# A change to a kernel

A Trainium2 kernel in raw Bass. Each change is traced through the code before it is run; then its result is given, and at the end why.

## The inputs

From the reference program:

~~~python
D_MODEL = 1024
BATCH = 1
SEQ = 256
DEPTH = 2
DEC_BATCH = 8
DEC_SEQ = 1
PAST_LEN = 256
PAGE_SIZE = 128
S5_WIDTH = D_MODEL // 4
S5_GROUP = 16
S5_GROUPS = S5_WIDTH // S5_GROUP
S5_STATE = 64
SB_HEADS = 4
SB_HEAD_DIM = 64
SB_WIDTH = SB_HEADS * SB_HEAD_DIM
SB_BLOCK = 128
SB_BIAS_INIT = -7.0
RET_WIDTH = D_MODEL - S5_WIDTH - SB_WIDTH
RET_HEADS = 4
RET_DV = RET_WIDTH // RET_HEADS
RET_DK = RET_DV // 2
RET_QK = RET_HEADS * RET_DK
RET_CHUNK = 128
ROPE_BASE = 10000.0
D_FF = 2816
CONV_W = 3
LN_EPS = 1e-5
RMS_EPS = 1e-6
ALPHA = (2.0 * DEPTH) ** 0.25
BETA = (8.0 * DEPTH) ** -0.25
SPLITS = [S5_WIDTH, SB_WIDTH, SB_WIDTH, SB_WIDTH, RET_QK, RET_QK, RET_WIDTH, RET_WIDTH]
D_IN = sum(SPLITS)
kernel_name = "hybrid_s5_stickbreak_retention_convffn_step"
F32 = jnp.float32
~~~

The reference program's inputs, by name, type and shape:

~~~text
x_prompt: float32 [1, 256, 1024]
x_sample: float32 [8, 1, 1024]
cache_k: float32 [2, 20, 128, 4, 64]
cache_v: float32 [2, 20, 128, 4, 64]
state_s5_re: float32 [2, 8, 16, 64]
state_s5_im: float32 [2, 8, 16, 64]
state_ret: float32 [2, 8, 4, 64, 128]
state_conv: float32 [2, 8, 2, 5632]
page_table: int32 [8, 2]
ln_in_g: float32 [1024]
ln_in_b: float32 [1024]
w_in: float32 [2, 1024, 2560]
s5_lambda_re: float32 [2, 16, 64]
s5_lambda_im: float32 [2, 16, 64]
s5_log_step: float32 [2, 16]
s5_b_re: float32 [2, 16, 64, 16]
s5_b_im: float32 [2, 16, 64, 16]
s5_c_re: float32 [2, 16, 16, 64]
s5_c_im: float32 [2, 16, 16, 64]
s5_d: float32 [2, 256]
s5_w_glu: float32 [2, 256, 256]
norm_a_g: float32 [2, 256]
norm_b_g: float32 [2, 256]
sb_logit_bias: float32 [2, 4]
ret_gn_g: float32 [2, 512]
ret_gn_b: float32 [2, 512]
w_out: float32 [2, 1024, 1024]
ln1_g: float32 [2, 1024]
ln1_b: float32 [2, 1024]
ffn_w_up: float32 [2, 1024, 5632]
ffn_conv_w: float32 [2, 3, 5632]
ffn_conv_b: float32 [2, 5632]
ffn_w_down: float32 [2, 2816, 1024]
ln2_g: float32 [2, 1024]
ln2_b: float32 [2, 1024]
~~~

## The kernel

This version passes the check below. Parts that the changes do not touch are left out, as marked.

~~~python
import math
from contextlib import ExitStack
import numpy as np
import concourse.bass as bass
from concourse import mybir
F32 = mybir.dt.float32
F32R = mybir.dt.float32r
ALU = mybir.AluOpType
ACT = mybir.ActivationFunctionType
P = 128
SEQ, NS = 256, 8
T = SEQ + NS
DEPTH, D_MODEL, D_FF = 2, 1024, 2816
KT = D_MODEL // P
FT = D_FF // P
HEADS, DH, DV = 4, 64, 128
PAGES, PAGE, POOL = 2, 128, 20
ALPHA = (2.0 * DEPTH) ** 0.25
# ... lines 19 to 22 left out
U, QB_, KB, VB_, QC, KC, VC, GC = 0, 2, 4, 6, 8, 10, 12, 16
N_IN, N_OUT, N_UP = 20, KT, 2 * FT
N_DOWN = KT * FT // 8
UNITS = N_IN + N_OUT + N_UP + N_DOWN
RING = 5
RAW, RAW_UP = 3, 2
RAWS = [RAW, RAW_UP, RAW, RAW_UP]
GB = T + 2
UP = N_IN + N_OUT
SPLIT = [i for i in range(N_IN, UNITS) if not UP <= i < UP + RAW_UP]
SPLITS = len(SPLIT)
# ... lines 34 to 50 stand in the diff
for _n, _w in PER.items():
    COL[_n] = _at
    _at += _w
PER_LAYER = _at - 2 * KT
N_VEC = 2 * KT + DEPTH * PER_LAYER
CONSTS = ["mean_v", "mean_d", "ident", "tri", "ones", "mask", "mean_w"]
# ... lines 57 to 64 left out
def hybrid_step(nc, A, O):
    with ExitStack() as ctx:
        sems = {}
        def S(name):
            if name not in sems:
                sems[name] = ctx.enter_context(nc.semaphore(name))
            return sems[name]
# ... lines 72 to 81 left out
        hb = at("hb", [P, N_IN, T])
# ... lines 83 to 90 left out
        VBC = at("VBC", [P, NS, DV])
# ... lines 92 to 104 left out
        ring = at("ring", [P, RING, 8, P])
# ... lines 106 to 135 left out
        sq2 = at("sq2", [P, 2, T])
        sg = sq2
        rs2 = at("rs2", [P, T])
        lnr = at("lnr", [P, T])
        sqt = at("sqt", [P, 3, T])
        acc = at("acc", [P, 2, T])
        rms2 = at("rms2", [P, 2, T], over=("sqt", 0))
        ysb = at("ysb", [P, 2, 256], over=("sqt", 0))
        sqa = at("sqa", [P, 2, T], over=("acc", 0))
# ... lines 145 to 161 left out
        gcol = at("gcol", [P, RAW, 2])
# ... lines 163 to 166 left out
        ps = ctx.enter_context(nc.psum_tensor("ps", [P, 8, 512], F32))
        def pv(L, name, i=0, n=1):
            c = L * PER_LAYER + COL[name] + i
            return vec[:, c:c + n]
        PER_LN = {"lnc": 1, "lnd": KT, "lnsq": KT, "lnmean": 1, "lnvar": 1, "lnmu2": 1,
                  "lnv": 1, "lnln": 1, "lnr": 1, "xn": KT, "zg": KT, "nmr": 1}
        def needq(eng, name, q, k):
            eng.wait_ge(S(name), q * PER_LN[name] + k)
# ... lines 175 to 179 left out
            def did(self, ins, name=None):
                name = name or self.own
                ins.then_inc(S(name), 1)
                self.n[name] = self.n.get(name, 0) + 1
                self.last = (name, self.n[name])
            def settle(self):
                if self.last:
                    self.eng.wait_ge(S(self.last[0]), self.last[1])
        def need(eng, name, L, k):
            eng.wait_ge(S(name), L * PERL[name] + k)
        def in_bank(i):
            return i if i < RAW else (i + 1) % 2
        PERL = {"in_evac": N_IN - RAW, "x": KT, "xo": KT // 2, "turns1": HJ, "lnacc1": 3,
                "lnacc2": 2,  "z": 16, "cf": 1, "s5st": 1, "tph": 2, "tab": 4, "cneg": 1, "bu": 4, "buev": 4,
                "s5rd": 2, "s5x": 2, "s5y": 2, "yd": 2, "gelu": 1,
                "glu": 2, "sig": 1, "ya": 1, "sqa": 1, "rms": 2, "rmsl": 1, "rmsr": 1, "cata": 2,
                "qk": 1, "trk": 1, "kd": 1, "trv": 2, "vt": 2, "trvb": 1, "vbt": 1,
                "vb": 2, "vbev": 2, "rin": 4, "ri": 4, "rstate": 1, "rso": 1, "srg": 1, "sr": 1, "qs": 5,
                "rsq": 1, "otev": 1, "rot": 1, "osamp": 1, "ro": 4, "oev": 4, "gmean": 4, "gd": 4, "gsq": 4,
                "gvar": 4, "gv1": 1, "gr": 1, "gsil": 2,
# ... lines 200 to 206 left out
        def by_pool(i):
            return i in (N_IN, N_IN + 1) or (i >= UP + N_UP and i % 2 == 0)
# ... lines 209 to 214 left out
        def ring_slot(n):
            return n % RING
        def sample_rows(bank, cols):
            return ps[:, bank, 0:cols].rearrange("p (k r) -> p k r", r=32)
        block = ctx.enter_context(nc.Block())
        @block.sync
# ... lines 221 to 226 stand in the diff
                    need(sp, "s5y", L - 1, 2)
                    need(sp, "cf", L - 1, 1)
                    need(sp, "glu", L - 1, 2)
                    need(sp, "bu", L - 1, 4)
                    sp.wait_ge(S("dve_x0"), L * 2)
                    sp.dma_start(s5in[:], A["s5in"][L]).then_inc(S("ld_s5in"), 16)
                    sp.dma_start(s5b[:], A["s5b"][L]).then_inc(S("ld_s5b"), 16)
                sp.dma_start(s5c[:], A["s5c"][L]).then_inc(S("ld_s5c"), 16)
                sp.dma_start(s5x0[:], A["s5x0"][L]).then_inc(S("ld_x0"), 16)
                sp.dma_start(wglu[:], A["wglu"][L]).then_inc(S("ld_wglu"), 16)
            def unit(L, i):
                n = L * UNITS + i
                if n >= RING:
                    former = n - RING
                    if former % UNITS in SPLIT:
# ... lines 242 to 248 stand in the diff
                    idx = sp.value_load(pidx[0:1, s:s + 1], min_val=0, max_val=POOL - 1)
                    src = A[what][L][bass.ds(idx, 1)].rearrange("a p c -> p (a c)")
                    sp.dma_start(kv[:, s // PAGES, s % PAGES], src).then_inc(S("ld_kv"), 16)
            for L in range(DEPTH):
                for i in range(4):
                    unit(L, i)
                    if L == 0 and i == 0:
                        sp.dma_start(s5b[:], A["s5b"][0]).then_inc(S("ld_s5b"), 16)
                        sp.dma_start(vec[:, 2 * KT:], A["vec"][:, 2 * KT:]).then_inc(S("ld_vec"), 16)
                if L == 0:
                    layer_params(0)
                    sp.dma_start(pidx[:], A["pages"]).then_inc(S("ld_pages"), 16)
                    sp.dma_start(cst[:, 2:], A["cst"][:, 2:]).then_inc(S("ld_cst"), 16)
                    sp.dma_start(rope[:], A["rope"]).then_inc(S("ld_tabs"), 16)
                    sp.dma_start(dtab[:], A["dtab"]).then_inc(S("ld_tabs"), 16)
                    sp.dma_start(kdec[:], A["kdec"]).then_inc(S("ld_tabs"), 16)
                    sp.dma_start(gam[:], A["gam"]).then_inc(S("ld_tabs"), 16)
                    sp.wait_ge(S("ld_pages"), 16)
                else:
                    sp.wait_ge(S("used"), UNITS * L)
                    need(sp, "spre", L - 1, 1)
                    sp.wait_ge(S("st_prev"), 16 * L)
                for i in range(4, 13):
# ... lines 272 to 274 left out
                    if i == 8:
                        sp.dma_start(SR[:], A["sret"][L]).then_inc(S("ld_sr"), 16)
                sp.dma_start(prev[:], A["prev"][L]).then_inc(S("ld_prev"), 16)
                need(sp, "sbzs", L, 1)
                for i in range(13, UNITS):
                    unit(L, i)
                    if i < 17:
# ... lines 282 to 291 stand in the diff
            mm = nc.tensor.matmul
            holder = {}
            def claim(bank, reader, L, k):
                if bank in holder:
                    h = holder[bank]
                    (needr if h[0] == "rawh" else needq if h[0] in PER_LN else need)(pe, *h)
                holder[bank] = (reader, L, k)
                return ps[:, bank]
            def unit_ready(n):
                pe.wait_ge(S(f"ld_w{ring_slot(n)}"), 16 * (n // RING + 1))
            def tile8(L, i, out, rhs, ready=None):
                n = L * UNITS + i
                unit_ready(n)
                for k in range(8):
                    if ready:
                        ready(k)
                    ins = mm(out, ring[:, ring_slot(n), k], rhs(k), start=(k == 0), stop=(k == 7))
                E.did(ins, "used")
            def split_product(out, i, b, hi, lo, start, stop):
                wh, wl = w_hi[:, split_slot(i), b], w_lo[:, split_slot(i), b]
                mm(out, wh, hi, start=start, stop=False)
                mm(out, wh, lo, start=False, stop=False)
                return mm(out, wl, hi, start=False, stop=stop)
            def ln_shift(q):
                bank = claim(4, "lnd", q, KT)
                E.did(mm(bank[:, 0:T], C["mean_v"], z[:, 0], start=True, stop=True), "lnc")
            def sum_banks(q):
                if q < 2 * DEPTH:
                    return claim(5, "rawh", q, 1), claim(6, "lnv", q, 1)
                return claim(5, "xn", q, KT), claim(6, "lnv", q, 1)
            def ln_most(q, b1, b2):
                need(pe, "lnacc1", 0, q + 1)
                mm(b1[:, 0:T], C["mean_d"], acc[:, 0], start=True, stop=False)
                need(pe, "lnacc2", 0, q)
                mm(b2[:, 0:T], C["mean_d"], acc[:, 1], start=True, stop=False)
            def ln_last(q, b1, b2):
                needq(pe, "lnd", q, KT)
                E.did(mm(b1[:, 0:T], C["mean_d"], z[:, KT - 1], start=False, stop=True), "lnmean")
                needq(pe, "lnsq", q, KT)
                E.did(mm(b2[:, 0:T], C["mean_d"], sqt[:, (KT - 1) % 3], start=False, stop=True), "lnvar")
# ... lines 332 to 335 left out
            def raw_unit(q, i):
                return q // 2 * UNITS + (UP if q % 2 else 0) + i
            def raw_tile(q, i, k, out):
                ins = mm(out[:, 0:GB], ring[:, ring_slot(raw_unit(q, i)), k], zgs[q % 2][:, k], start=(k == 0),
                         stop=(k == KT - 1))
                if k == KT - 1:
# ... lines 342 to 351 stand in the diff
                            need(pe, "lnacc1", 0, 1)
                            mm(b1[:, 0:T], C["mean_d"], acc[:, 0], start=True, stop=False)
                        if t == KT - 1:
                            E.did(mm(b1[:, 0:T], C["mean_d"], z[:, t], start=False, stop=True), "lnmean")
                        needq(pe, "lnsq", q, t + 1)
                        E.did(mm(b2[:, 0:T], C["mean_d"], sqt[:, t % 3], start=(t == 0), stop=(t == KT - 1)),
                              "lnvar" if t == KT - 1 else "lnsq_pe")
                else:
                    for k in range(KT):
# ... lines 361 to 364 left out
                        needq(pe, "zg", q, k + 1)
                        raw_tile(q, 0, k, out)
            def raw_next(q, i):
                out = claim(i, "rawh", q, i + 1)
                unit_ready(raw_unit(q, i))
                for k in range(KT):
                    raw_tile(q, i, k, out)
            def s5_b(L, hf, c):
                pe.wait_ge(S("ld_s5b"), 16 * (L + 1))
                needr(pe, "rawh", 2 * L, hf + 1)
                for jj in range(HJ):
                    bank = claim(4 + jj, "buev", L, 2 * hf + c + 1)
                    ins = mm(bank[:, 0:T], s5b[32 * jj:32 * jj + 32, c, hf * P:(hf + 1) * P],
                             hb[32 * jj:32 * jj + 32, U + hf], start=True, stop=True)
                E.did(ins, "bu")
            def s5_c(L, hf):
# ... lines 381 to 384 left out
                bank = claim(2, "yd", L, hf + 1)
                for c, X in enumerate((P1, P3)):
                    for jj in range(HJ):
                        mm(bank[32 * jj:32 * jj + 32, 0:SEQ], cf[:, c, hf * HJ + jj], X[:, jj, 0:SEQ],
                           start=(c == 0), stop=(c == 1), tile_position=(0, 32 * jj))
                for c in range(2):
                    for jj in range(HJ):
                        j = hf * HJ + jj
                        ins = mm(bank[32 * jj:32 * jj + 32, SEQ:T], s5c[:, c, j], s5o[:, c, j, 1:NS + 1],
                                 start=(c == 0), stop=(c == 1), tile_position=(0, 32 * jj))
                E.did(ins, "s5y")
            def s5_glu(L):
                need(pe, "gelu", L, 1)
                pe.wait_ge(S("ld_wglu"), 16 * (L + 1))
                for m in range(2):
                    bank = claim(2 + m, "sig", L, 1)
                    for k in range(2):
                        ins = mm(bank[:, 0:T], wglu[:, k, m * P:(m + 1) * P], yg[:, k],
                                 start=(k == 0), stop=(k == 1))
                    E.did(ins, "glu")
            def rms(L, sq, wait, reader, name, b):
                need(pe, wait, L, 1)
                bank = claim(b, reader, L, 1)
                for k in range(2):
                    ins = mm(bank[:, 0:T], C["mean_w"], sq[:, k], start=(k == 0), stop=(k == 1))
                E.did(ins, name)
            def transposes(L):
                need(pe, "in_evac", L, VC + 4 - RAW)
                for tt in range(2):
                    bank = claim(4 + tt, "vt", L, tt + 1)
                    for h in range(HEADS):
                        ins = nc.tensor.transpose(bank[:, h * P:(h + 1) * P],
                                                  hb[:, VC + h, tt * P:(tt + 1) * P], C["ident"])
# ... lines 418 to 424 stand in the diff
                            ins = mm(bank[32 * h:32 * h + 32, b * DV:(b + 1) * DV], v, C["ident"], start=True, stop=True,
                                     tile_position=(0, 32 * h))
                    E.did(ins, "vb")
            def k_transposes(L):
                need(pe, "qk", L, 1)
                bank = claim(2, "kd", L, 1)
                for tt in range(2):
                    for half in range(2):
                        ins = nc.tensor.transpose(bank[:, tt * 256 + half * P:tt * 256 + (half + 1) * P],
                                                  hb[:, KC + half, tt * P:(tt + 1) * P], C["ident"])
                E.did(ins, "trk")
            def causal(bank, h, k0, q0):
                r = slice(64 * (h % 2), 64 * (h % 2) + 64)
                kk, qq = hb[r, k0 + h // 2], hb[r, q0 + h // 2]
                mm(bank[:, 0:SEQ], kk[:, 0:P], qq[:, 0:SEQ], start=True, stop=True)
                return mm(bank[:, SEQ:DEC], kk[:, P:SEQ], qq[:, P:SEQ], start=True, stop=True)
            def ret_inner(L):
                need(pe, "qk", L, 1)
                banks = [claim(4 + h, "ri", L, h + 1) for h in range(HEADS)]
                for k0, q0, o0, o1 in ((0, 0, 0, SEQ), (P, P, SEQ, DEC)):
                    for half in range(2):
                        for h in range(HEADS):
                            r = slice(32 * h, 32 * h + 32)
                            ins = mm(banks[h][:, o0:o1], hb[r, KC + half, k0:k0 + P], hb[r, QC + half, q0:SEQ],
                                     start=(half == 0), stop=(half == 1))
                            if k0 and half:
                                E.did(ins, "rin")
            def ret_state(L):
                need(pe, "kd", L, 1)
                need(pe, "vt", L, 2)
                bank = claim(3, "rso", L, 1)
                for h in range(HEADS):
                    o = bank[64 * (h % 2):64 * (h % 2) + 64, (h // 2) * DV:(h // 2 + 1) * DV]
                    for tt in range(2):
                        ins = mm(o, KD[:, tt, 64 * h:64 * h + 64], VT[:, tt, h * DV:(h + 1) * DV],
                                 start=(tt == 0), stop=(tt == 1))
                E.did(ins, "rstate")
            def ret_samples(L):
                need(pe, "srg", L, 1)
                need(pe, "qs", L, 5)
                bank = claim(2, "osamp", L, 1)
                for half in range(2):
                    mm(bank[:, 256:288], C["ones"], qkd[:, half].rearrange("p b h -> p (b h)"),
                       start=(half == 0), stop=(half == 1))
                for bl in range(2):
                    for half in range(2):
                        for g in range(4):
                            ins = mm(bank[32 * g:32 * g + HEADS, bl * DV:(bl + 1) * DV], qsd[:, half, 2 * g + bl],
                                     SR[:, 2 * g + bl, half], start=(half == 0), stop=(half == 1),
                                     tile_position=(0, 32 * g))
                E.did(ins, "rsq")
            def ret_samples_turn(L):
                need(pe, "otev", L, 1)
                bank = claim(6, "osamp", L, 1)
# ... lines 479 to 481 left out
            def ret_out(L):
                need(pe, "vt", L, 2)
                for h in range(HEADS):
                    need(pe, "ri", L, h + 1)
                    bank = claim(OUT_BANK[h], "oev", L, h + 1)
                    mm(bank[:, 0:SEQ], VT[:, 0, h * DV:(h + 1) * DV], RI[:, h, 0:SEQ], start=True, stop=False)
                    E.did(mm(bank[:, P:SEQ], VT[:, 1, h * DV:(h + 1) * DV], RI[:, h, SEQ:DEC], start=False, stop=True),
                          "ro")
            def gn_means(L):
                need(pe, "osamp", L, 1)
                for h in range(HEADS):
                    need(pe, "oev", L, h + 1)
                    bank = claim(4 + h, "gd", L, h + 1)
                    E.did(mm(bank[:, 0:T], C["mean_v"], Oh[:, h], start=True, stop=True), "gmean")
            def gn_vars(L):
                for h in range(HEADS):
                    need(pe, "gsq", L, h + 1)
                    bank = claim(4 + h, "gv1", L, 1)
                    E.did(mm(bank[:, 0:T], C["mean_v"], sqo[:, h], start=True, stop=True), "gvar")
            def vb_transposes(L):
                need(pe, "in_evac", L, VB_ + 2 - RAW)
                bank = claim(3, "vbt", L, 1)
                for tt in range(2):
                    for ht in range(2):
                        ins = nc.tensor.transpose(bank[:, tt * 256 + ht * P:tt * 256 + (ht + 1) * P],
                                                  hb[:, VB_ + ht, tt * P:(tt + 1) * P], C["ident"])
# ... lines 508 to 515 stand in the diff
                need(pe, "qb", L, 2)
                pe.wait_ge(S("ld_kv"), 16 * NS * PAGES * (2 * L + 1))
                bank = claim(2, "zrow", L, 1)
                for bl in range(2):
                    for ht in range(2):
                        for g in range(4):
                            k = 2 * bl + ht
                            ins = mm(bank[32 * g:32 * g + 32, 0:2 * P].rearrange("p (a c) -> p a c", a=2),
# ... lines 524 to 526 left out
            def sb_sample_turn(L):
                need(pe, "zrow", L, 1)
                bank = claim(3, "zs", L, 1)
# ... lines 530 to 532 left out
            def sb_tails(L):
                need(pe, "spl", L, 1)
                for h in range(HEADS):
                    bank = claim(4 + h, "zsub", L, h + 1)
                    s0, s1 = SPL[:, h * DEC:h * DEC + SEQ], SPL[:, h * DEC + SEQ:(h + 1) * DEC]
                    mm(bank[:, 0:SEQ], C["tri"], s0, start=True, stop=False)
                    mm(bank[:, P:SEQ], C["ones"], s1, start=False, stop=True)
                    E.did(mm(bank[:, SEQ:DEC], C["tri"], s1, start=True, stop=True), "sbs")
                bank = claim(3, "zsubs", L, 1)
                s0, s1 = SPL[:, 4 * DEC:4 * DEC + 32], SPL[:, 4 * DEC + 32:4 * DEC + 64]
                mm(bank[:, 0:32], C["tri"], s0, start=True, stop=False)
                mm(bank[:, 0:32], C["ones"], s1, start=False, stop=True)
                E.did(mm(bank[:, 32:64], C["tri"], s1, start=True, stop=True), "sbss")
            def sb_values(L):
                need(pe, "w", L, 1)
                need(pe, "vbt", L, 1)
                for ht in range(2):
                    bank = claim(6 + ht, "ybev", L, ht + 1)
                    for h in (2 * ht, 2 * ht + 1):
# ... lines 552 to 554 left out
                        mm(o[:, 0:SEQ], VBt[:, 0, 64 * h:64 * h + 64], w0, start=True, stop=False,
                           tile_position=(0, r))
                        ins = mm(o[:, P:SEQ], VBt[:, 1, 64 * h:64 * h + 64], w1, start=False, stop=True,
                                 tile_position=(0, r))
                    E.did(ins, "sby")
            def sb_sample_values(L):
                need(pe, "w", L, 1)
                pe.wait_ge(S("ld_kv"), 16 * NS * PAGES * (2 * L + 2))
                bank = claim(3, "ysev", L, 1)
                for bl in range(2):
                    for pg in range(PAGES):
                        for g in range(4):
                            b = 2 * g + bl
                            wc = 4 * DEC + 32 * pg + 4 * b
                            ins = mm(bank[32 * g:32 * g + HEADS, 256 * bl:256 * bl + 256], Z[:, wc:wc + HEADS],
                                     kv[:, b, pg], start=(pg == 0), stop=(pg == 1), tile_position=(0, 32 * g))
                E.did(ins, "sbys")
            def sb_values_turn(L):
                need(pe, "ysev", L, 1)
                bank = claim(3, "ybs", L, 1)
                for bl in range(2):
                    for ht in range(2):
# ... lines 577 to 585 stand in the diff
                for i in range(1, RAW):
                    raw_next(2 * L, i)
                    if i == at_["b00"]:
                        s5_b(L, 0, 0)
                for i in range(RAW, N_IN):
                    out = claim(in_bank(i), "in_evac", L, i - RAW + 1)[:, 0:T]
                    tile8(L, i, out, lambda k: x[:, k],
                          (lambda k: need(pe, "x", L, k + 1)) if i == RAW else None)
# ... lines 594 to 597 left out
                    if i == at_["ss"]:
                        sb_sample_scores(L)
                    if i == at_["sc"]:
# ... lines 601 to 604 left out
                    if i == at_["c0"]:
                        s5_c(L, 0)
                    if i == at_["vbt"]:
                        vb_transposes(L)
                    if i == at_["tails"]:
                        sb_tails(L)
                    if i == at_["c1"]:
                        s5_c(L, 1)
                    if i == at_["glu"]:
                        s5_glu(L)
                    if L == 0 and i == at_["vt"]:
                        transposes(L)
                    if i == at_["inner"]:
# ... lines 618 to 623 stand in the diff
                        sb_sample_values(L)
                    if i == at_["rsq"]:
                        ret_samples(L)
                    if i == at_["rt"]:
                        ret_samples_turn(L)
                    if i == at_["yt"]:
                        sb_values_turn(L)
                    if L > 0 and i == at_["vt"]:
# ... lines 632 to 638 stand in the diff
                    if i == at_["rms"]:
                        rms(L, sqa, "sqa", "rmsl", "rms", 2)
                        rms(L, sq2, "sqb", "rmsl", "rms", 3)
                    if i == at_["gvar"]:
                        gn_vars(L)
                ret_state(L)
                outs = [claim(OUT_AT[i], "z", L, i + 1)[:, 0:T] for i in range(3)]
                for k in range(KT):
                    for i in range(3):
                        if k == 0:
                            wait_low(pe, L, N_IN + i)
                        need(pe, "cat_lo_dve" if k > 3 else "cat_lo_pool", L, k % 4 + 1)
                        ins = split_product(outs[i], N_IN + i, k, cat_hi[:, k], cat_lo[:, k], k == 0, k == KT - 1)
                        if k == KT - 1:
                            E.did(ins, "used")
                for i in range(3, N_OUT):
                    out = claim(OUT_AT[i % 4], "z", L, i + 1)[:, 0:T]
                    wait_low(pe, L, N_IN + i)
                    for k in range(KT):
                        ins = split_product(out, N_IN + i, k, cat_hi[:, k], cat_lo[:, k], k == 0, k == KT - 1)
# ... lines 659 to 665 left out
                for i in range(RAW_UP, N_UP):
                    out, u = claim(i % 4, "up_free", L, i + 1)[:, 0:T], UP + i
# ... lines 668 to 673 left out
                for m in range(KT):
                    out = claim(m % 4, "z", L, 8 + m + 1)[:, 0:T]
# ... lines 676 to 690 left out
            ln_sums(2 * DEPTH)
# ... lines 692 to 702 left out
        def bcast(ap, shape, axis):
            return ap.unsqueeze(axis).to_broadcast(shape)
        @block.scalar
        def _(act):
            E = Engine(act, "act_step")
            f = nc.scalar.activation
            def split_hi(L, i):
                n = L * UNITS + i
                act.wait_ge(S(f"ld_w{ring_slot(n)}"), 16 * (n // RING + 1))
                if SPLIT.index(i) < SRING:
                    need(act, "sbys", L, 1)
                else:
                    former = SPLIT[SPLIT.index(i) - SRING]
                    act.wait_ge(S("used"), L * UNITS + former + 1)
                E.did(nc.scalar.copy(w_hi[:, split_slot(i)], ring[:, ring_slot(n)]), "w_hi")
            def logs():
                nc.scalar.preload_act_table_set("natural_log_exp_and_others")
            def square(q, t):
# ... lines 721 to 724 left out
                E.did(f(sqt[:, t % 3], z[:, t], ACT.Square), "lnsq")
# ... lines 726 to 772 left out
            def ln_up(L):
# ... lines 774 to 777 left out
                needq(act, "xn", q - 1, KT)
                act.wait_ge(S("st_kv"), 16 * (L + 1))
                def between(t):
                    if t == 2:
                        split_hi(L, N_IN + 7)
                    if t in (4, 5):
                        split_hi(L, UP + RAW_UP + t - 4)
                ln_scaled(q, gb, between)
                act.wait_ge(S("st_sr"), 16 * (L + 1))
                def upper(t):
# ... lines 788 to 791 left out
                    E.did(nc.scalar.copy(x_hi[:, t], x[:, t]), "x_hi")
                for t in range(1, KT, 2):
                    needq(act, "xn", q, t + 1)
# ... lines 795 to 808 left out
            def ln_end():
                q = 2 * DEPTH
                logs()
                needq(act, "xn", q - 1, KT)
                for t in range(KT):
                    needq(act, "lnd", q, t + 1)
                    square(q, t)
                rate(q)
                g, b = pv(DEPTH - 1, "ln2_g", 0, 8), pv(DEPTH - 1, "ln2_b", 0, 8)
                for t in range(KT):
                    needq(act, "xn", q, t + 1)
# ... lines 820 to 832 left out
            def s5_tables(L, hf):
# ... lines 834 to 838 left out
                E.did(f(TS, TS, ACT.Sin, scale=TWO_PI_IN), "tab")
                E.did(f(TC, TC, ACT.Sin, bias=halfpi[:], scale=-TWO_PI_IN), "tab")
# ... lines 841 to 843 left out
            def s5_evac(L, hf, c):
# ... lines 845 to 847 left out
                E.did(nc.scalar.copy((BR, BI)[c], ps[:, 4:8, 0:T]), "buev")
# ... lines 849 to 855 left out
            def sb_logs(L):
                logs()
# ... lines 858 to 860 left out
                E.did(f(SPL[:], SPL[:], ACT.Ln, bias=1.0), "spe")
            def v_tokens(L):
                for tt in range(2):
                    need(act, "trv", L, tt + 1)
                    E.did(nc.scalar.copy(VT[:, tt], ps[:, 4 + tt]), "vt")
# ... lines 866 to 872 stand in the diff
                E.did(nc.scalar.copy(cat_hi[:, k], cat[k]), "cat_hi")
            def gate(L, p):
                need(act, "up_free", L, 2 * p + 2)
                c = conv[:, (2 * p + 1) % CSLOTS]
                E.did(f(c, c, ACT.Silu), "fs")
            def hidden_hi(L, p):
# ... lines 879 to 881 left out
                E.did(nc.scalar.copy(hff_hi[:, p], conv[:, (2 * p + 1) % CSLOTS]), "hff_hi")
            act.dma_start(s5in[:], A["s5in"][0]).then_inc(S("ld_s5in"), 16)
            act.dma_start(vec[:, 0:2 * KT], A["vec"][:, 0:2 * KT]).then_inc(S("ld_vec0"), 16)
            act.dma_start(steps[:], A["steps"]).then_inc(S("ld_steps"), 16)
            logs()
# ... lines 887 to 889 left out
            for L in range(DEPTH):
                at_ = AT[L]
                ln_in(L)
                for i in range(RAW, N_IN):
                    tile_done(act, L, i)
                    if L > 0 and i == RAW:
                        act.wait_ge(S("st_kv"), 16 * L)
                    E.did(nc.scalar.copy(hb[:, i], ps[:, in_bank(i), 0:T]), "in_evac")
                    if i == 3:
                        E.settle()
                        needr(act, "rawh", 2 * L, RAW)
                        need(act, "qz0", L, 1)
                        for c in range(2):
                            r = slice(64 * c, 64 * c + 64)
                            E.did(nc.scalar.copy(qz[r, :, c:c + 103:34].rearrange("p g (b h) -> p g b h", b=2),
# ... lines 905 to 910 left out
                    if L == 0 and i == RAW:
# ... lines 912 to 916 left out
                    if i == at_["ss"]:
# ... lines 918 to 921 left out
                    if i == at_["sc"]:
                        need(act, "zst", L, 1)
                        E.did(nc.scalar.copy(Z[:, 4 * DEC:4 * DEC + 64].rearrange("p (k r) -> p k r", r=8),
                                             sample_rows(3, 2 * P)[:, :, 0:8]), "zs")
                        sb_first(L)
                    if i == at_["vbt"]:
                        need(act, "trvb", L, 1)
                        E.did(nc.scalar.copy(VBt[:], ps[:, 3].rearrange("p (a b) -> p a b", a=2)), "vbt")
                        E.settle()
                        act.dma_start(O["kv"][L], hb[:, KB:KB + 4]).then_inc(S("st_kv"), 16)
                    if i == at_["tab"]:
                        s5_tables(L, 1)
                    if i == at_["logs"]:
                        sb_logs(L)
                    if i == at_["srg"]:
                        act.wait_ge(S("ld_sr"), 16 * (L + 1))
                        act.wait_ge(S("ld_tabs"), 64)
                        E.did(nc.scalar.mul(SR[:], SR[:], gam[:, 0:1]), "srg")
                    if i == at_["c1"]:
                        need(act, "zmin", L, 1)
                        E.did(f(Z[:], Z[:], ACT.Exp), "wexp")
                        need(act, "yd", L, 2)
                        E.did(f(yg[:], yd[:], ACT.Gelu_apprx_tanh), "gelu")
                    if i == at_["glu"]:
                        need(act, "glu", L, 2)
# ... lines 947 to 952 stand in the diff
                    if i == at_["rsq"]:
                        need(act, "rsq", L, 1)
# ... lines 955 to 969 stand in the diff
                        need(act, "ybev", L, 2)
                        need(act, "ybs", L, 1)
                        E.did(f(sq2[:], yb[:], ACT.Square), "sqb")
                        for h in range(HEADS):
                            need(act, "gd", L, h + 1)
                            E.did(f(sqo[:, h], Oh[:, h], ACT.Square), "gsq")
                    if i == at_["rms"]:
                        need(act, "rms", L, 2)
# ... lines 978 to 980 left out
                        split_hi(L, N_IN + 2)
                    if i == at_["gvar"]:
                        for k in range(4):
                            branch_hi(L, k)
                        need(act, "gvar", L, HEADS)
# ... lines 986 to 993 left out
                split_hi(L, N_IN + 3)
# ... lines 995 to 997 left out
                E.did(nc.scalar.copy(RSO[:], ps[:, 3, 0:2 * DV].rearrange("p (a b) -> p a b", a=2)), "rso")
                for u in (N_IN + 4, N_IN + 5, N_IN + 6):
                    split_hi(L, u)
                act.wait_ge(S("rso"), L + 1)
                act.dma_start(O["rprompt"][L], RSO[:]).then_inc(S("st_rso"), 16)
                ln_up(L)
                for i in range(N_UP):
# ... lines 1005 to 1017 left out
                    split_hi(L, UP + i + 4)
# ... lines 1019 to 1022 left out
                for d in range(4, N_DOWN):
                    split_hi(L, UP + N_UP + d)
                    if L + 1 < DEPTH:
                        if d in S5_ACT:
                            s5_params(L + 1, S5_ACT.index(d))
                            if d == S5_ACT[2]:
                                neg_c(L + 1)
                        for jj in range(HJ):
                            if d == TURNS_AT[1][jj]:
                                s5_turns_up(L + 1, jj)
# ... lines 1033 to 1045 stand in the diff
            E.did(nc.vector.memset(rnd[:], ROUND), "eps_set")
            E.did(nc.vector.memset(qsd[:], 0.0))
            E.did(nc.vector.memset(ps[:, 5], 0.0), "eps_set")
            E.settle()
            def seq(*makers):
                for m in makers:
                    E.settle()
                    E.did(m())
            def ln_diff(q, t):
                if q > 0:
                    E.settle()
                E.did(tt(z[:, t], z[:, t], ps[:, 4, 0:T], ALU.subtract), "lnd")
                if q > 0:
                    ln_add(q, t)
            def ln_add(q, t):
                if 0 < t < KT - 1:
                    E.settle()
                    E.did(tt(acc[:, 0], z[:, 0] if t == 1 else acc[:, 0], z[:, t], ALU.add),
# ... lines 1064 to 1069 left out
            def raw_sum(q, i):
                E.did(tt(raw_out(q, i), ps[:, i, 0:T], lnr[:], ALU.mult))
# ... lines 1072 to 1075 left out
            def ln_rate(q):
                needq(dve, "lnmu2", q, 1)
                needq(dve, "lnvar", q, 1)
                E.settle()
                E.did(tt(lnr[:], ps[:, 6, 0:T], rs2[:], ALU.subtract), "lnv")
            def ln_center(q, t0, t1):
                mean = bcast(ps[:, 5, 0:T], [P, t1 - t0, T], 1)
                E.did(tt(z[:, t0:t1], z[:, t0:t1], mean, ALU.subtract))
            def ln_nmr(q):
                needq(dve, "lnr", q, 1)
                E.settle()
                E.did(stt(rs2[:], ps[:, 5, 0:T], -1.0, lnr[:], ALU.mult, ALU.mult), "nmr")
            def ln_xn(t):
                E.did(tt(z[:, t], z[:, t], lnr[:], ALU.mult), "xn")
            def ln_tail_in(L):
                q = 2 * L
                ln_rate(q)
                needq(dve, "zg", q, KT)
                needq(dve, "lnsq", q, KT)
                ln_center(q, 0, 3)
# ... lines 1096 to 1098 left out
                for t in range(3):
                    ln_xn(t)
                ln_center(q, 3, KT)
                raw_add(q, 0)
                E.settle()
                for t in range(3, KT):
                    ln_xn(t)
                for i in range(1, RAW):
# ... lines 1107 to 1110 left out
            def ln_tail_up(L):
                q = 2 * L + 1
                needq(dve, "zg", q, KT)
                needq(dve, "lnsq", q, KT)
                needq(dve, "lnmu2", q, 1)
                ln_center(q, 0, 5)
                ln_rate(q)
                ln_center(q, 5, KT)
                ln_nmr(q)
                g, b = pv(L, "ln1_g", 0, 8), pv(L, "ln1_b", 0, 8)
                def low(t):
                    need(dve, "x_hi", L, t + 1)
                    E.did(tt(x_lo[:, t], x[:, t], x_hi[:, t].bitcast(F32), ALU.subtract), "x_lo")
                for t in range(0, KT, 2):
                    ln_xn(t)
                    ln_xn(t + 1)
                    needq(dve, "xn", q, t + 1)
# ... lines 1128 to 1133 left out
                low(KT - 2)
                low(KT - 1)
                for i in range(RAW_UP):
                    if i > 0:
                        raw_columns(q, i)
# ... lines 1139 to 1163 stand in the diff
                E.did(tt(w_lo[:, slot], ring[:, ring_slot(L * UNITS + i)], w_hi[:, slot].bitcast(F32), ALU.subtract),
                      "w_lo_dve")
            def gated(L, p):
                need(dve, "fs", L, p + 1)
                c = conv[:, (2 * p + 1) % CSLOTS]
                E.did(tt(c, conv[:, 2 * p % CSLOTS], c, ALU.mult), "prod")
            lr, li = s5in[:, 0], s5in[:, 1]
            dt, ldr, t4, n, r, sn, cs, ab, den, t0, t1, t2, t3 = (disc[:, i] for i in range(13))
# ... lines 1172 to 1174 left out
            def s5_rates(L):
# ... lines 1176 to 1178 left out
                seq(lambda: tt(t0, li, dt, ALU.mult))
            def s5_angle(L):
                seq(lambda: ts(n, t0, 1.0 / TWO_PI, ROUND, ALU.mult, ALU.add),
                    lambda: ts(n, n, -ROUND, None, ALU.add),
                    lambda: stt(r, n, -TWO_PI_HI, t0, ALU.mult, ALU.add),
# ... lines 1184 to 1187 left out
            def s5_turns(L):
                seq(lambda: ts(fhi[:], r, 1.0 / TWO_PI, ROUND_15, ALU.mult, ALU.add),
                    lambda: ts(fhi[:], fhi[:], -ROUND_15, None, ALU.add),
                    lambda: ts(t1, r, 1.0 / TWO_PI, None, ALU.mult))
                E.settle()
                E.did(tt(flo[:], t1, fhi[:], ALU.subtract), "turned")
            def s5_den(L):
                seq(lambda: tt(den, lr, lr, ALU.mult),
                    lambda: tt(t1, li, li, ALU.mult),
                    lambda: tt(den, den, t1, ALU.add),
                    lambda: nc.vector.reciprocal(den, den))
            def s5_factor(L):
# ... lines 1200 to 1205 left out
                E.did(ts(t0, are[:], -1.0, None, ALU.add))
                E.did(tt(t2, aim[:], li, ALU.mult))
                E.did(tt(t3, aim[:], lr, ALU.mult))
                E.settle()
                E.did(tt(t1, t0, lr, ALU.mult))
                E.did(tt(t4, t0, li, ALU.mult))
                E.settle()
                E.did(tt(t1, t1, t2, ALU.add))
                E.did(tt(t3, t3, t4, ALU.subtract))
                E.settle()
                E.did(tt(fre[:], t1, den, ALU.mult))
                E.did(tt(fim[:], t3, den, ALU.mult))
            def s5_readout(L):
                need(dve, "cneg", L, 1)
                fr, fi = (bcast(v[:], [P, J, 32], 2) for v in (fre, fim))
# ... lines 1221 to 1227 left out
                E.did(tt(cf[:, 1], cf[:, 1], cft[:, 1], ALU.subtract), "cf")
            def s5_phases(L, hf, part=None):
# ... lines 1230 to 1232 left out
                st = bcast(steps[:], [P, HJ, SEQ], 1)
                fh = bcast(fhi[:, hf * HJ:(hf + 1) * HJ], [P, HJ, SEQ], 2)
                fl = bcast(flo[:, hf * HJ:(hf + 1) * HJ], [P, HJ, SEQ], 2)
# ... lines 1236 to 1238 left out
                if part in (1, None):
                    seq(lambda: tt(p, p, q, ALU.subtract),
# ... lines 1241 to 1244 left out
                if part in (3, None):
                    E.settle()
                    E.did(tt(p, p, q, ALU.subtract), "tph" if L == 0 else None)
# ... lines 1248 to 1580 left out
        def _(pool):
# ... lines 1582 to 1598 left out
            for L in range(DEPTH):
                need(pool, "s5st", L, 1)
                pool.dma_start(O["s5"][L], s5o[:]).then_inc(S("st_s5"), 16)
# ... lines 1602 to 1606 left out
                pool.dma_start(O["rsample"][L], SR[:]).then_inc(S("st_sr"), 16)
                ln_squares(2 * L + 1)
                need(pool, "spre", L, 1)
                pool.dma_start(O["convprev"][L], prev[:, :, 1]).then_inc(S("st_prev"), 16)
# ... lines 1611 to 1617 left out
                pool.dma_start(O["conv"][L], cout[:]).then_inc(S("st_conv"), 16)
# ... lines 1619 to 1625 left out
            for name in ("st_s5", "st_prev", "st_conv"):
                pool.wait_ge(S(name), 16 * DEPTH)
# ... lines 1628 to 1699 left out
_OUTS = {"y": (P, KT, T), "kv": (DEPTH, P, 4, T), "s5": (DEPTH, P, 2, J, NS + 1), "rprompt": (DEPTH, P, 2, DV),
         "rsample": (DEPTH, P, NS, 2, DV), "conv": (DEPTH, P, N_UP, 10), "convprev": (DEPTH, P, N_UP, NS)}
def kernel(**inputs):
# ... lines 1703 to 1706 left out
    A = {k: nc.dram_tensor(f"in_{k}", v.shape, mybir.dt.from_np(v.dtype), kind="ExternalInput").ap()
         for k, v in arrays.items()}
    O = {k: nc.dram_tensor(f"out_{k}", s, F32, kind="ExternalOutput").ap() for k, s in _OUTS.items()}
# ... lines 1710 to 1725 left out
~~~

## The check

Each version is built for the chip and then run in the instruction-level simulator with its race detector on. The run must end, and the outputs must be finite and agree with the reference within bounds. A version can fail by a data race, a semaphore race, a deadlock, NaN or inf, wrong values, a read of memory that it has not written, or a refusal by the build. The simulator fills memory that was never written with NaN and refuses most reads of bytes that still belong to an earlier tile.

## Change 1, to the kernel above

~~~diff
--- before.py
+++ after.py
@@ -34,17 +34,20 @@
 SRING = 4
 OUT_BANK = [4, 5, 6, 7]
 OUT_AT = [1, 2, 0, 3]
+VB_BANK = [4, 2]
+WARM = [4, 3]
+Y_PARTS = [[(0, 3), (3, 6)], [(6, 8)]]
 CSLOTS = 8
 S5_ACT = [4, 6, 8]
 S5_DVE = [1, 3, 4, 5, 8, 9]
 PHASES_AT = [6, 10, 12, 14]
 TURNS_AT = [[5, 6, 6, 7], [16, 17, 18, 19]]
-AT = [{"b00": 3, "b01": 4, "ss": 6, "sc": 7, "tab": 8, "vbt": 8, "b10": 9, "b11": 10, "c0": 10, "logs": 10, "srg": 12,
-       "tails": 14, "c1": 15, "glu": 16, "inner": 17, "kt": 17, "values": 17, "sv": 17, "rsq": 17, "vt": 16,
-       "rt": 18, "yt": 18, "out": 18, "vb": 18, "gmean": 18, "rms": 18, "gvar": 18},
+AT = [{"b00": 3, "b01": 4, "ss": 6, "sc": 7, "tab": 8, "vbt": 8, "b10": 9, "b11": 11, "c0": 11, "logs": 10, "srg": 12,
+       "tails": 15, "c1": 16, "vt": 16, "glu": 17, "inner": 17, "kt": 17, "vb": 17, "values": 17, "sv": 17, "rsq": 17,
+       "rt": 18, "yt": 18, "out": 18, "gmean": 18, "rms": 18, "gvar": 18},
       {"b00": 2, "b01": 3, "ss": 4, "tab": 4, "sc": 5, "b10": 6, "b11": 7, "c0": 7, "logs": 7, "vbt": 8, "srg": 12,
-       "tails": 10, "c1": 11, "glu": 13, "inner": 13, "kt": 13, "values": 14, "sv": 14, "rsq": 14, "vt": 15,
-       "rt": 15, "yt": 15, "out": 16, "vb": 17, "gmean": 17, "rms": 17, "gvar": 18}]
+       "tails": 11, "c1": 11, "glu": 13, "inner": 13, "kt": 13, "values": 14, "sv": 14, "rsq": 14, "vt": 15,
+       "rt": 15, "yt": 15, "out": 16, "vb": 16, "gmean": 17, "rms": 17, "gvar": 18}]
 PER = {"norm_a_g": 2, "norm_b_g": 2, "gn_g": 4, "gn_b": 4, "ln1_g": 8, "ln1_b": 8, "ln2_g": 8,
        "ln2_b": 8, "s5_d": 2, "cw0": N_UP, "cw1": N_UP, "cw2": N_UP, "cb": N_UP, "bias": HEADS, "biasr": 1}
 COL, _at = {}, 2 * KT
@@ -221,6 +224,7 @@
         def _(sp):
             sp.dma_start(cst[:, 0:2], A["cst"][:, 0:2]).then_inc(S("ld_means"), 16)
             sp.dma_start(z[:, 0:KT // 2], A["xT"][:, 0:KT // 2]).then_inc(S("ld_xa"), 16)
+            sp.dma_start(ring[:, 0, 0:KT // 2], A["units"][0][:, 0:KT // 2]).then_inc(S("ld_wa"), 16)
             sp.dma_start(z[:, KT // 2:], A["xT"][:, KT // 2:]).then_inc(S("ld_xb"), 16)
             def layer_params(L):
                 if L > 0:
@@ -242,7 +246,8 @@
                         wait_low(sp, former // UNITS, former % UNITS)
                     else:
                         sp.wait_ge(S("used"), former + 1)
-                sp.dma_start(ring[:, ring_slot(n)], A["units"][n]).then_inc(S(f"ld_w{ring_slot(n)}"), 16)
+                k = KT // 2 if n == 0 else 0
+                sp.dma_start(ring[:, ring_slot(n), k:], A["units"][n][:, k:]).then_inc(S(f"ld_w{ring_slot(n)}"), 16)
             def pages(L, what, part=0, parts=1):
                 n = NS * PAGES // parts
                 for s in range(part * n, (part + 1) * n):
@@ -282,10 +287,10 @@
                         pages(L, "vpool", i - 13, 4)
                     if i == UP + N_UP // 2 and L + 1 < DEPTH:
                         layer_params(L + 1)
-            for t in (0, KT // 2):
-                need(sp, "x", DEPTH, t + KT // 2)
-                sp.dma_start(O["y"][:, t:t + KT // 2], x[:, t:t + KT // 2]).then_inc(S("st_y"), 16)
-            sp.wait_ge(S("st_y"), 32)
+            for t0, t1 in Y_PARTS[0]:
+                need(sp, "x", DEPTH, t1)
+                sp.dma_start(O["y"][:, t0:t1], x[:, t0:t1]).then_inc(S("st_y"), 16)
+            sp.wait_ge(S("st_y"), 16 * len(Y_PARTS[0]))
         @block.tensor
         def _(pe):
             E = Engine(pe, "pe_step")
@@ -342,10 +347,15 @@
                     E.did(ins, "used")
             def raw_first(q):
                 out = claim(0, "rawh", q, 1)
-                unit_ready(raw_unit(q, 0))
+                if q == 0:
+                    pe.wait_ge(S("ld_wa"), 16)
+                else:
+                    unit_ready(raw_unit(q, 0))
                 if q == 0:
                     b1, b2 = sum_banks(q)
                     for t in range(KT):
+                        if t == KT // 2:
+                            unit_ready(0)
                         needq(pe, "zg", q, t + 1)
                         raw_tile(q, 0, t, out)
                         if t == KT - 2:
@@ -418,7 +428,7 @@
                     E.did(ins, "trv")
             def v_samples(L):
                 for half in range(2):
-                    bank = claim(2 + half, "vbev", L, half + 1)
+                    bank = claim(VB_BANK[L] + half, "vbev", L, half + 1)
                     for b in range(4):
                         for h in range(HEADS):
                             v = hb[:, VC + h, SEQ + 4 * half + b:SEQ + 4 * half + b + 1].to_broadcast([P, 32])
@@ -508,8 +518,8 @@
                 E.did(ins, "trvb")
             def sb_scores(L):
                 needr(pe, "rawh", 2 * L, RAW)
-                need(pe, "in_evac", L, KB + 2 - RAW)
                 for h in range(HEADS):
+                    need(pe, "in_evac", L, KB + 1 + h // 2 - RAW)
                     bank = claim(4 + h, "zev", L, h + 1)
                     E.did(causal(bank, h, KB, QB_), "sbz")
             def sb_sample_scores(L):
@@ -577,9 +587,15 @@
                         c = (2 * bl + ht) * P
                         ins = nc.tensor.transpose(bank[:, c:c + P], ysb[:, bl, ht * P:(ht + 1) * P], C["ident"])
                 E.did(ins, "yst")
+            def warm(n):
+                for _ in range(n):
+                    mm(ps[:, 7, 0:T], sq2[:, 0, 0:P], sq2[:, 0], start=True, stop=True)
+            pe.wait_ge(S("warm"), 1)
+            warm(WARM[0])
             pe.wait_ge(S("ld_means"), 16)
             pe.wait_ge(S("ld_xa"), 16)
             ln_shift(0)
+            warm(WARM[1])
             for L in range(DEPTH):
                 at_ = AT[L]
                 raw_first(2 * L)
@@ -618,6 +634,8 @@
                         ret_inner(L)
                     if i == at_["kt"]:
                         k_transposes(L)
+                    if L == 0 and i == at_["vb"]:
+                        v_samples(L)
                     if i == at_["values"]:
                         sb_values(L)
                     if i == at_["sv"]:
@@ -632,7 +650,7 @@
                         transposes(L)
                     if i == at_["out"]:
                         ret_out(L)
-                    if i == at_["vb"]:
+                    if L > 0 and i == at_["vb"]:
                         v_samples(L)
                     if i == at_["gmean"]:
                         gn_means(L)
@@ -866,7 +884,7 @@
             def v_spread(L):
                 for half in range(2):
                     need(act, "vb", L, half + 1)
-                    E.did(nc.scalar.copy(VBC[:, 4 * half:4 * half + 4], ps[:, 2 + half].rearrange("p (b e) -> p b e", b=4)),
+                    E.did(nc.scalar.copy(VBC[:, 4 * half:4 * half + 4], ps[:, VB_BANK[L] + half].rearrange("p (b e) -> p b e", b=4)),
                           "vbev")
             def branch_hi(L, k):
                 need(act, *branch_done(L, k))
@@ -947,6 +965,8 @@
                         E.did(f(sg[:], ps[:, 2:4, 0:T], ACT.Sigmoid), "sig")
                     if L == 0 and i == at_["vt"]:
                         v_tokens(L)
+                    if L == 0 and i == at_["vb"]:
+                        v_spread(L)
                     if i == at_["sv"]:
                         need(act, "sbys", L, 1)
                         E.did(nc.scalar.copy(ysb[:], ps[:, 3].rearrange("p (a b) -> p a b", a=2)), "ysev")
@@ -955,15 +975,20 @@
                         E.did(nc.scalar.copy(ots[:], ps[:, 2, 0:2 * DV]), "otev")
                         need(act, "ya", L, 1)
                         E.did(f(sqa[:], yg[:], ACT.Square), "sqa")
+                        if L == 0:
+                            split_hi(L, N_IN)
+                            split_hi(L, N_IN + 1)
                     if L > 0 and i == at_["vt"]:
                         v_tokens(L)
                     if i == at_["out"]:
-                        split_hi(L, N_IN)
+                        if L > 0:
+                            split_hi(L, N_IN)
                         for h in range(HEADS):
                             need(act, "ro", L, h + 1)
                             E.did(nc.scalar.copy(Oh[:, h, 0:SEQ], ps[:, OUT_BANK[h], 0:SEQ]), "oev")
-                        split_hi(L, N_IN + 1)
-                    if i == at_["vb"]:
+                        if L > 0:
+                            split_hi(L, N_IN + 1)
+                    if L > 0 and i == at_["vb"]:
                         v_spread(L)
                     if i == at_["gmean"]:
                         logs()
@@ -1033,13 +1058,18 @@
                         if d == 20:
                             s5_tables(L + 1, 0)
             ln_end()
+            for t0, t1 in Y_PARTS[1]:
+                need(act, "x", DEPTH, t1)
+                act.dma_start(O["y"][:, t0:t1], x[:, t0:t1]).then_inc(S("st_ya"), 16)
             for name in ("st_kv", "st_rso", "st_sr"):
                 act.wait_ge(S(name), 16 * DEPTH)
+            act.wait_ge(S("st_ya"), 16 * len(Y_PARTS[1]))
         @block.vector
         def _(dve):
             E = Engine(dve, "dve_step")
             tt, ts, stt = nc.vector.tensor_tensor, nc.vector.tensor_scalar, nc.vector.scalar_tensor_tensor
             cp = nc.vector.tensor_copy
+            E.did(nc.vector.memset(sq2[:, 0], 0.0), "warm")
             E.did(nc.vector.memset(eps_all[:, 0:1], LN_EPS), "eps_set")
             E.did(nc.vector.memset(eps_all[:, 1:2], RMS_EPS), "eps_set")
             E.did(nc.vector.memset(halfpi[:], math.pi / 2), "eps_set")
@@ -1139,25 +1169,16 @@
                         raw_sum(q, i)
                     raw_add(q, i)
             def ln_tail(q):
-                needq(dve, "lnmu2", q, 1)
-                needq(dve, "lnsq", q, 4)
-                def center(t0, t1):
-                    mean = bcast(ps[:, 5, 0:T], [P, t1 - t0, T], 1)
-                    E.did(tt(z[:, t0:t1], z[:, t0:t1], mean, ALU.subtract))
-                E.settle()
-                center(0, 2)
-                needq(dve, "lnvar", q, 1)
-                E.did(tt(lnr[:], ps[:, 6, 0:T], rs2[:], ALU.subtract), "lnv")
+                ln_rate(q)
                 needq(dve, "lnsq", q, KT)
-                center(2, 5)
+                ln_center(q, 0, 3)
                 needq(dve, "lnr", q, 1)
-                E.settle()
-                for t in range(5):
-                    E.did(tt(z[:, t], z[:, t], lnr[:], ALU.mult), "xn")
-                center(5, KT)
-                E.settle()
-                for t in range(5, KT):
-                    E.did(tt(z[:, t], z[:, t], lnr[:], ALU.mult), "xn")
+                for t0, t1, t2 in ((0, 3, 5), (3, 5, KT), (5, KT, KT)):
+                    E.settle()
+                    for t in range(t0, t1):
+                        ln_xn(t)
+                    if t2 > t1:
+                        ln_center(q, t1, t2)
             def split_lo(L, i):
                 need(dve, "w_hi", L, SPLIT.index(i) + 1)
                 slot = split_slot(i)
~~~

### Trace

1. Hunks in order.
 - Constants: `VB_BANK`, `WARM` and `Y_PARTS` are new. `AT[0]` moves b11 and c0 to 11, tails 15, c1 16, glu 17, vb 17. `AT[1]` moves tails to 11 and vb to 16.
 - SP start: first half of unit 0 goes to `ring[:, 0, 0:4]` under the new `ld_wa`; `unit` loads the rest under `ld_w0`.
 - SP end: y leaves in parts (0,3) and (3,6), `st_y`.
 - PE: `raw_first` waits split; `v_samples` banks depend on L; `sb_scores` has per-head waits; `warm` writes bank 7 from `sq2`; `v_samples` moves before `sb_values` for L = 0.
 - ACT: `v_spread` banks and position; `split_hi(N_IN)` and `split_hi(N_IN + 1)` earlier for L = 0; y part (6,8) with `st_ya`.
 - DVE: memset of `sq2[:, 0]`; `ln_tail` rebuilt on helpers.

2. Unit 0. Can a matmul read `ring[:, 0, k]` before its half landed? For k = 0..3 PE has waited `ld_wa` at 16, which one DMA raises. At t = 4, `unit_ready(0)` waits `ld_w0` at 16*(0//5+1) = 16, raised by the `k = 4` load. Two separate semaphores follow the skill's DMA rule of one semaphore per in-flight transfer. Unit 5 reuses slot 0: SP waits `used` at 1, whose increment sits on unit 0's k = 7 matmul, so both halves have been read. For n > 0, `k = 0` gives the old transfer.

3. Final store. `need(sp, "x", DEPTH, t1)` waits for 16+3 = 19, then 22; ACT waits for 24. The increments of `x` in `ln_end` are left out; the loop there runs t upward on ACT, and the old waits (20, 24) also counted tiles in that order. `st_y` ends at 32 = 16*2, and `st_ya` at 16, each waited by its issuer. The two engines store disjoint columns. Settled on the printed lines.

4. Warm matmuls. Who writes `sq2[:, 0]` first? `E.did(nc.vector.memset(sq2[:, 0], 0.0), "warm")`, and PE waits `warm` at 1 before `warm(4)`. Lhs is [128,128], rhs [128,264], out 264 fp32 columns of bank 7, within 2 KiB; both operands share one dtype. `eps_set` counts are unchanged since the memset has its own name.

5. Do later writers meet those reads or bank 7? The first printed writer of `sq2` is ACT's sigmoid into `sg`, behind `need(act, "glu", L, 2)`, and PE completes matmuls in program order, so the warm reads are over. Bank 7 is next written by `s5_b` on PE, with start=True, and read after `bu`. The DVE memset of PSUM touches bank 5 only. Whether a left-out buffer overlays `sq2` is not visible.

6. `sb_scores`. h = 0, 1 wait in_evac KB+1-3 = 2, so units 3 and 4 are in `hb`; they read hb[4] and hb[2], the latter covered by `rawh` RAW. h = 2, 3 wait for 3, covering unit 5; they read hb[5] and hb[3]. Exact, since ACT increments in order from unit 3.

7. L = 0 schedule on PE. At 16: c1, then transposes to banks 4 and 5, reader `vt`. At 17: glu (2, 3), inner (4..7, reader `ri`), kt (bank 2, waits `sig`), vb, values, sv, rsq. `claim(4)` and `claim(5)` in `v_samples` wait `ri` 1 and 2. Then `sb_values` takes 6 and 7 behind `ri` 3 and 4, and at 18 `ret_out` takes 4 and 5 behind `vbev` 1 and 2. ACT reads `VB_BANK[L] + half`, the same banks, after `vb` half+1. No two engines share a bank without a wait between them.

8. Is there a cycle at 17? ACT does glu, then `v_spread`, then sv. `v_spread` waits `vb`, which waits `ri`. The DVE order is left out, yet `ri` must precede `ysev`, `otev` and `ybev` there, because `sb_values` already waited `ri` for banks 6 and 7 in the passing code. What may precede `ri` on DVE (`sig`, `wexp`, `gelu`) ACT issues before `v_spread`. No cycle is visible.

9. At 16, ACT's c1 waits `zmin` and `yd` 2; tails went out at 15 and c1 at 16 on PE, ahead of everything waiting on ACT. Transposes need in_evac 13, units up to 15, copied earlier. glu at 17 needs `gelu`, issued at ACT's 16. The order of vt against glu flips on both engines together.

10. b11 and c0 at 11, logs still 10. ACT now runs `sb_logs` before the second evacuation of half 1. `E.did(f(SPL[:], SPL[:], ACT.Ln, bias=1.0), "spe")` does not use BR or BI; its waits (858-860) are left out. A cycle would need DVE to withhold SPL's input until `buev` 4; SPL appears to be prepared near sc at 7. Copy works in any table set, so the table switch does no harm.

11. `VBC` written earlier for L = 0. The SR update's consumer is left out. Formerly `vbev` implied that `rsq` had read SR; now `v_samples` precedes `ret_samples`. If the updater's engine has by then waited only `vbev`, SR could be overwritten during the read. The code names `rsq` as a separate semaphore, and ACT waits it; the updater's own wait cannot be read. This stays the main open point.

12. Early `split_hi(0, 20)` and `(0, 21)`. Guard: `need(act, "sbys", L, 1)`, already passed in sv. Loads: unit 20 needs `used` 16, unit 21 needs 17; PE has issued units 15 and 16 by i = 17. ACT's `w_hi` order stays 20, 21, 22. The waits are met without anything ACT still owes.

13. L = 1, vb at 16. PE's order is out then `v_samples`, banks 2 and 3, whose holders are `osamp` and `ybs`. ACT now blocks on `vb` before copying unit 17. `osamp` would have to depend on unit 17, a gate unit (GC = 16), to close a cycle; the gate enters through `gsil` on ACT and is needed after the means. VBC's old readers were followed by `st_sr`, waited in `ln_up(0)`. Tails at 11 still precedes c1 at 11.

14. `ln_tail`. `ln_rate` waits `lnmu2` and `lnvar`, settles, writes `lnr`. Then `lnsq` KT and center(0,3): PE's reads of z ended with `lnvar`, ACT's squares with `lnsq`. Loop: settle, xn 0..2, center 3..4; settle, xn 3..4, center 5..7; settle, xn 5..7, with no empty center as t2 = t1 = 8. Each settle waits the last center, so the DVE read-after-write the skill's Vector page warns about is covered. Total `xn` is 8, and every tile is centred once. ACT's rate follows its squares, so `lnmu2` does not depend on the removed early centering.

15. Weighing: printed lines close the warm operands, the split load, banks 4 and 5, and `ln_tail`. The riskiest new access is `v_samples` into banks 4 and 5 at L = 0, closed by `bank = claim(VB_BANK[L] + half, "vbev", L, half + 1)` waiting `ri`. Left over are the unseen SR update (a data race) and, less likely, an unseen DVE order (a hang). The forecast is a pass.

Verdict before the run: it passes the check (chance of passing: 77 in 100).

### Result

The version passed the check. It also gave the right result on a Trainium2 chip.

## Why change 1 passed

A near version failed with a data race:

~~~text
RaceCondition: Single-core race (core 0)
WRITE(acc_105) without proper synchronization with prior op READ(acc_105) which is PE instruction #8, but this WRITE is only synchronized with PE instructions through #5.
Prior Instruction I-1515 :  PE Matmult out=[dt.float32@ps_set+3584:[[4096, 128], [1, 264]]] in=[dt.float32@acc_105_set:[[528, 128], [1, 264]], dt.float32@acc_105_set:[[528, 128], [1, 128]]] start_tensor_calc=True stop_tensor_calc=True tile_size=(128, 128) tile_position=(0, 0) 
[cut]
~~~

From that version to this one:

~~~diff
--- before.py
+++ after.py
@@ -590,5 +590,5 @@
             def warm(n):
                 for _ in range(n):
-                    mm(ps[:, 7, 0:T], acc[:, 0, 0:P], acc[:, 0], start=True, stop=True)
+                    mm(ps[:, 7, 0:T], sq2[:, 0, 0:P], sq2[:, 0], start=True, stop=True)
             pe.wait_ge(S("warm"), 1)
             warm(WARM[0])
@@ -1070,5 +1070,5 @@
             tt, ts, stt = nc.vector.tensor_tensor, nc.vector.tensor_scalar, nc.vector.scalar_tensor_tensor
             cp = nc.vector.tensor_copy
-            E.did(nc.vector.memset(acc[:, 0], 0.0), "warm")
+            E.did(nc.vector.memset(sq2[:, 0], 0.0), "warm")
             E.did(nc.vector.memset(eps_all[:, 0:1], LN_EPS), "eps_set")
             E.did(nc.vector.memset(eps_all[:, 1:2], RMS_EPS), "eps_set")
~~~

The riskiest place is the scratch operand of the warm-up matmuls. `warm(WARM[1])`, three matmuls, is issued after `ln_shift(0)`; none of the seven raises a semaphore. The first `did` on PE is the `lnc` increment in `ln_shift`, so a wait on `lnc` covers the four matmuls before it and not the three after it.

In the near version the operand was `acc[:, 0]`. Counting from 1, PE runs four warm matmuls, then `ln_shift` as #5, then #6 to #8. The message says the write of `acc` is ordered through #5 while the read is #8: the last warm matmul. The output at `ps_set+3584` is bank 7 (7*512 elements). The writer is likely the Vector add into `acc[:, 0]` in `ln_add`; the message does not name it.

`mm(ps[:, 7, 0:T], sq2[:, 0, 0:P], sq2[:, 0], start=True, stop=True)` moves the read to a buffer whose next printed writer is the sigmoid into `sg`, behind `need(act, "glu", L, 2)`. Those `glu` matmuls come later on PE, and the skill's PSUM page has matmuls complete in program order. The rule, from the code and message: a buffer that another engine reads may be rewritten only after a wait that covers that engine's last read. The memset itself is ordered by `warm`.

The trace in hindsight. Step 5 decided it: it named the first printed writer of `sq2` and the `glu` wait that puts it after every warm read. Step 4 ran only `warm(4)`; the three matmuls after `ln_shift`, the ones the near version raced on, were covered only by step 5's general argument.

Step 3 says "Settled on the printed lines" although the increments of `x` that it rests on are left out. Recounted: `x` waits of 19, 22 and 24; `in_evac` 2 and 3 for the scores, 13 for the transposes; `used` 16 and 17.

Steps 8, 10, 11 and 13 rested on left-out lines for the DVE order, the table waits and the SR update, and step 5 left a possible overlay of `sq2` open. The passing run settles these for the simulator; the right result on the chip adds one run, not a proof of order.

To carry over. When dummy matmuls without a semaphore are added, count which of them come after the last increment that the scratch buffer's next writer waits on, and choose a buffer whose next writer waits on a later matmul.
